# A change to a kernel

A Trainium2 kernel in Tile. Each change is traced through the code before it is run; then its result is given, and at the end why.

## The inputs

From the reference program:

~~~python
D_MODEL = 1024
BATCH = 1
SEQ = 256
DEPTH = 2
N_MIXERS = 2
N_Q_HEADS = 8
N_KV_HEADS = 2
HEAD_DIM = D_MODEL // N_Q_HEADS
Q_PER_KV = N_Q_HEADS // N_KV_HEADS
ROT_DIM = HEAD_DIM // 4
ROPE_THETA = 500000.0
WINDOW = 128
BLOCK = 128
D_RNN = 3 * D_MODEL // 2
N_RNN_BLOCKS = 16
RNN_BLOCK_W = D_RNN // N_RNN_BLOCKS
CONV_W = 4
CONV_LEFT = 2
LRU_C = 8.0
D_FF = 4 * D_MODEL
DN_ALPHA = (2.0 * DEPTH) ** 0.25
DN_BETA = (8.0 * DEPTH) ** -0.25
LN_EPS = 1e-5
ADA_INIT = 0.5
N_ATTN_LAYERS = (DEPTH + N_MIXERS - 1) // N_MIXERS
N_RNN_LAYERS = DEPTH // N_MIXERS
DEPTH_2 = 1
GRID_W = 64
CTX_LEN = 256
D_HY = D_MODEL // 4
D_HG = D_MODEL // 2
D_FN = D_MODEL // 4
D_MIX = D_HY + D_HG + D_FN
HY_ORDER = 2
HY_SHORT_CONV = 3
HY_BANDS = 16
HY_EMB_DIM = 1 + 2 * HY_BANDS
HY_FILTER_HIDDEN = 64
HY_DECAY_TARGET = 1e-2
HY_FAST_DECAY_PCT = 0.3
HY_SLOW_DECAY_PCT = 1.5
D_HY_PROJ = (HY_ORDER + 1) * D_HY
HG_HEAD_DIM = 128
HG_HEADS = D_HG // HG_HEAD_DIM
HG_CHUNK = 64
FN_GROUPS = 4
def setup_inputs(seed=0):
    out = dict(first_inputs(seed))
    for name, value in second_inputs(seed + 1).items():
        if name != "x":
            out[name + "_2"] = value
    return out
def setup_inputs(seed=0):
    import zlib
    import numpy as np
    out = dict(_drawn_inputs(seed))
    spreads = {}
    factors = {'attn_sinks': 8.0,
     'rnn_conv_b': 3.234,
     'rnn_b_a': 31.35,
     'rnn_b_x': 27.615,
     'ctx_2': 25.58,
     'c_ctx_2': 8.0,
     'hy_conv_b_2': 4.297,
     'hy_filt_b1_2': 2.976,
     'hy_filt_b2_2': 2.761,
     'hy_bias_2': 2.977,
     'hg_norm_g_2': 2.816,
     'fn_b_2': 8.0,
     'fn_norm_g_2': 2.697,
     'hy_filt_freq_2': 2.799,
     'hy_norm_g_2': 4.267}
    for name, (base, spread) in spreads.items():
        noise = np.random.default_rng([zlib.crc32(name.encode()), seed]).standard_normal(out[name].shape)
        drawn = base * np.exp(spread * noise) if base else spread * noise
        out[name] = __import__('jax').numpy.asarray(drawn.astype(out[name].dtype))
    for name, factor in factors.items():
        out[name] = (out[name] * factor).astype(out[name].dtype)
    return out
~~~

## The kernel

This version passes the check below. Parts that the changes do not touch are left out, as marked.

~~~python
import math
from contextlib import ExitStack
import numpy as np
import concourse.bass as bass
import concourse.tile as tile
from concourse import mybir
from concourse._compat import with_exitstack
F32 = mybir.dt.float32
F32R = mybir.dt.float32r
I32 = mybir.dt.int32
AF = mybir.ActivationFunctionType
OP = mybir.AluOpType
AX = mybir.AxisListType
PSUM = bass.MemoryType.PSUM
D = 1024
# ... lines 16 to 24 left out
def _consts():
# ... lines 26 to 80 left out
    fl = np.concatenate([np.cos(tl), np.sin(tl)], 1)
    c["c_fl"] = np.ascontiguousarray(fl.reshape(2, 128, 512).transpose(1, 0, 2), dtype=f)
# ... lines 83 to 93 left out
    c["c_hyz"] = np.ascontiguousarray(z.T)
    d = np.linspace(math.log(1e-2) / 1.5, math.log(1e-2) / 0.3, 256, dtype=f)
    dec = np.exp(-tt * np.abs(d)[None, :]).astype(f)
    c["c_dec"] = np.ascontiguousarray(dec.reshape(2, 128, 256).transpose(1, 0, 2))
# ... lines 98 to 105 left out
class Stream:
    def __init__(self, tc, stage, parts, depth, ahead):
        self.tc, self.nc, self.stage, self.parts = tc, tc.nc, stage, parts
        self.depth, self.ahead = depth, ahead
# ... lines 110 to 115 stand in the diff
        self.items.append((tag, ap, False, fn))
    def load_to(self, n):
        while self.loaded < min(n, len(self.items)):
            i = self.loaded
            tag, ap, split, fn = self.items[i]
            t = self.stage.tile([128, 2048], F32, name="stg")
            dst = t[:, :int(np.prod(ap.shape[1:]))]
            if len(ap.shape) == 3:
                dst = dst.rearrange("p (a b) -> p a b", a=ap.shape[1])
            elif len(ap.shape) == 4:
                dst = dst.rearrange("p (a b c) -> p a b c", a=ap.shape[1], b=ap.shape[2])
            self.nc.sync.dma_start(dst, ap)
            self.t[i] = t
            self.loaded += 1
    def split_to(self, n):
        nc = self.nc
        while self.split < min(n, len(self.items)):
            i = self.split
            if self.items[i][2]:
                t = self.t.pop(i)
                parts = []
                with ExitStack() as es:
                    for ins in self.hold:
                        es.enter_context(self.tc.issue_after(ins))
                    self.hold = []
                    size = int(np.prod(self.items[i][1].shape[1:]))
                    for q in range(2):
                        sl = slice(1024 * q, min(1024 * q + 1024, size))
                        w = sl.stop - sl.start
                        h = self.parts.tile([128, 1024], F32R, name="wh")[:, :w]
                        l = self.parts.tile([128, 1024], F32R, name="wl")[:, :w]
                        nc.scalar.activation(h, t[:, sl], AF.Copy)
                        nc.vector.tensor_sub(l, t[:, sl], h.bitcast(F32))
                        parts.append((h, l))
                sh = self.items[i][1].shape
                self.hl[i] = Block(parts, sh[1], 2048 // sh[1])
            self.split += 1
    def step(self, ahead=None):
        ahead = self.ahead if ahead is None else ahead
        i = self.pos
        self.load_to(i + self.depth)
        k, n = i + 1, 0
        while k < len(self.items) and n < ahead and k < i + self.depth:
            n += self.items[k][2]
            k += 1
        self.split_to(k)
# ... lines 162 to 168 stand in the diff
        while True:
            got = self.step(ahead)
            if got is not None:
                assert got[0] == tag, (got[0], tag)
                return got[1]
    def split_ahead(self):
        k = self.pos
        while k < len(self.items) and not self.items[k][2]:
# ... lines 177 to 179 left out
    def drain(self):
        while self.pos < len(self.items) and self.items[self.pos][3] is not None:
            self.step()
@with_exitstack
def tile_model(ctx: ExitStack, tc: tile.TileContext, A, out, dbg=None):
    nc = tc.nc
    PE, V, SC, GP = nc.tensor, nc.vector, nc.scalar, nc.gpsimd
    cst = ctx.enter_context(tc.tile_pool(name="cst", bufs=1))
    stage = ctx.enter_context(tc.tile_pool(name="stage", bufs=NSTAGE))
    parts = ctx.enter_context(tc.tile_pool(name="parts", bufs=NPART))
    res = ctx.enter_context(tc.tile_pool(name="res", bufs=3))
    sml = ctx.enter_context(tc.tile_pool(name="sml", bufs=2))
    def dump(name, ap):
        if dbg and name in dbg:
            dst = dbg[name]
            nc.sync.dma_start(dst, ap)
    W = Stream(tc, stage, parts, NSTAGE, 1)
# ... lines 197 to 226 left out
    csil = cst.tile([128, 3, 8], F32, name="csil")
    for i, (dst, col) in enumerate(((cS, 0), (cS2, 0), (cS2, 1))):
        silu_col(csil[:, i], craw[:, i])
        V.tensor_copy(dst[:, :, col], csil[:, i])
    def newton_rsqrt(y, v, iters=3):
        n = v.shape[1]
        t = sml.tile([128, 8], F32, name="nwt")
        ti = sml.tile([128, 8], I32, name="nwi")
        V.tensor_scalar(ti[:, :n], v.bitcast(I32), 1, None, op0=OP.logical_shift_right)
        V.tensor_scalar(y.bitcast(I32), ti[:, :n], -1.0, float(0x5F3759DF), op0=OP.mult, op1=OP.add)
        for _ in range(iters):
# ... lines 238 to 240 left out
    def rsqrt_col(y, v, eps):
        t = sml.tile([128, 4], F32, name="rqt")
        ti = sml.tile([128, 1], I32, name="rqi")
# ... lines 244 to 247 left out
        for _ in range(3):
            V.scalar_tensor_tensor(t[:, 2:3], y, t[:, 1:2], y, op0=OP.mult, op1=OP.mult)
            V.scalar_tensor_tensor(y, t[:, 2:3], 1.5, y, op0=OP.add, op1=OP.mult)
    def mm3(o, a, b, first, last):
        (ah, al), (bh, bl) = a, b
        PE.matmul(o, ah, bh, start=first, stop=False)
        PE.matmul(o, ah, bl, start=False, stop=False)
        PE.matmul(o, al, bh, start=False, stop=last)
    pes = ExitStack()
    psA = pes.enter_context(tc.tile_pool(name="psA", bufs=4, space=PSUM))
    psB = pes.enter_context(tc.tile_pool(name="psB", bufs=3, space=PSUM))
    psC = pes.enter_context(tc.tile_pool(name="psC", bufs=1, space=PSUM))
    def accb():
        return psA.tile([128, 512], F32, name="acc")
    def gen():
        return psB.tile([128, 512], F32, name="gen")
# ... lines 264 to 269 stand in the diff
        def step(kc, last):
            def fn(t):
                if kc == 0:
                    st["ps"] = psC.tile([128, 512], F32, name="adaps")
                tv = t.rearrange("p (k g n) -> p k g n", k=nk, g=4)
                for j in range(nk):
                    k = kc * nk + j
                    for g in range(4):
# ... lines 278 to 286 stand in the diff
            W.fill(key, ap, step(kc, kc == 8 // nk - 1))
    ADP = {}
    def ada_fill_v(key, col, wv, c0, n, fin):
        st = {}
        nk = 512 // n
        def step(kc, last):
            def fn(t):
                if kc == 0:
                    st["acc"] = ADP["pool"].tile([128, 4 * n], F32, name="adav")
                acc = st["acc"]
                tv = t.rearrange("p (k m) -> p k m", k=nk)
                for j in range(nk):
                    k = kc * nk + j
                    if k == 0:
                        V.tensor_scalar(acc, tv[:, j, :], col[:, k:k + 1], None, op0=OP.mult)
# ... lines 302 to 308 stand in the diff
            W.fill(key, ap, step(kc, kc == 8 // nk - 1))
    def sum_cols(acc, n):
        ps = gen()
        pv = ps[:, 0:8 * n].rearrange("p (k s) -> p k s", k=8)
        for s in range(n):
            for k in range(8):
                PE.matmul(pv[:, k, s:s + 1], acc[:, 1024 * s + k:1024 * s + 1024:8], one, start=True, stop=True)
# ... lines 316 to 322 stand in the diff
            PE.matmul(ps, one.to_broadcast([128, 128]), acc[:, sl], start=True, stop=True)
            V.scalar_tensor_tensor(dst[:, sl], ps, float(add), dst[:, sl], op0=OP.add, op1=OP.add)
        return dst
    def to_cols(R, row):
        ps = gen()
        pv = ps[:, 0:16].rearrange("p (k s) -> p k s", k=8)
        for r in range(2):
            for k in range(8):
                PE.matmul(pv[64 * r:64 * r + 64, k, :], R[:, k::8], ident[:, 32 * r + row::64], start=True, stop=True)
        return pv
    def row_of(g):
# ... lines 334 to 340 stand in the diff
            for q in range(per):
                PE.matmul(ps[:, q * n:(q + 1) * n], row_of(groups[j * per + q]), R[:, :n],
                          start=True, stop=True)
            sl = slice(512 * j, 512 * j + 512)
            V.scalar_tensor_tensor(dst[:, sl], ps, float(add), dst[:, sl], op0=OP.add, op1=OP.add)
        return dst
    def ln_rows(pool, i, j):
        g = pool.tile([128, D], F32, name="lng", bufs=1)
        b = pool.tile([128, D], F32, name="lnb", bufs=1)
        for t, n in ((g, "ln_g"), (b, "ln_b")):
            v = A[n][i, j]
            GP.dma_start(t, bass.AP(tensor=v.tensor, offset=v.offset, ap=[[0, 128], [1, D]]))
        return g, b
    gbc = cst.tile([128, 3, 2, 8], F32, name="gbc")
    for n, (i, j) in enumerate(((0, 0), (0, 1), (1, 0))):
        GP.dma_start(gbc[:, n, 0, :], A["ln_g"][i, j].rearrange("(p k) -> p k", k=8))
        GP.dma_start(gbc[:, n, 1, :], A["ln_b"][i, j].rearrange("(p k) -> p k", k=8))
    adb = cst.tile([128, 4, 2, 8], F32, name="adb")
    for n in range(4):
        b = A["ada_b"][n // 2, n % 2]
        GP.dma_start(adb[:, n], b[0:2048].rearrange("(s p k) -> p s k", s=2, k=8))
    adb2 = cst.tile([128, 4, 8], F32, name="adb2")
    for n, o in enumerate((0, 1024, 3072, 4096)):
        GP.dma_start(adb2[:, n], A["ada_b_2"][0, o:o + 1024].rearrange("(p k) -> p k", k=8))
    MOD = {}
    def ada1(i, j):
        wv = A["ada_w"][i, j].rearrange("(p k) n -> p k n", k=8)
        bv = A["ada_b"][i, j]
        idx = 2 * i + j
        def fin_ss(R, v=False):
# ... lines 371 to 391 left out
    ADA1 = {(i, j): ada1(i, j) for i in range(2) for j in range(2)}
    ss2 = cst.tile([128, 6, 8], F32, name="ss2")
    def ada2(third):
        wv = A["ada_w_2"][0].rearrange("(p k) n -> p k n", k=8)
        bv = A["ada_b_2"][0]
        def fin(R):
            for row in range(2):
                pv = to_cols(R, row)
                V.tensor_add(ss2[:, 2 * row], pv[:, :, 0], adb2[:, 0])
                V.scalar_tensor_tensor(ss2[:, 2 * row + 1], pv[:, :, 1], 1.0, adb2[:, 1], op0=OP.add, op1=OP.add)
                V.tensor_mul(ss2[:, 2 * row + 1], ss2[:, 2 * row + 1], nr[:, 0])
        def fin_v(acc):
            if third == 1:
                MOD["g2"] = gate_sums(acc[:, 0:1024], 0.0, bv[2048:3072])
                pv = sum_cols(acc[:, 1024:2048], 1)
                V.tensor_add(ss2[:, 4], pv[:, :, 0], adb2[:, 2])
            else:
                MOD["g5"] = gate_sums(acc[:, 1024:2048], 0.0, bv[5120:6144])
                pv = sum_cols(acc[:, 0:1024], 1)
                V.scalar_tensor_tensor(ss2[:, 5], pv[:, :, 0], 1.0, adb2[:, 3], op0=OP.add, op1=OP.add)
                V.tensor_mul(ss2[:, 5], ss2[:, 5], nr[:, 1])
        if third:
            return lambda: ada_fill_v("ada", csil[:, 1], wv, 2048 * third, 512, fin_v)
        return lambda: ada_fill("ada", cS2, wv, 0, 512, fin)
# ... lines 416 to 420 left out
    def collect(jobs):
        keep, W.items = W.items, []
        for j in jobs:
            j()
        got, W.items = W.items, keep
        return got
    def spread(n_main, emit, fl):
        done = 0
        for i in range(n_main):
            emit(i)
            want = len(fl) * (i + 1) // n_main
# ... lines 432 to 456 stand in the diff
        W.add("attn_out", wo[:, 2 * m:2 * m + 2, :])
    def mlp_items(i, fl):
        w1, w2 = kview("mlp_w1", i), rview("mlp_w2", i)
        order = []
        for b in range(17):
            if b < 16:
                order.append(("w1", w1[:, :, 256 * b:256 * b + 256]))
# ... lines 464 to 472 stand in the diff
        wo_ = rview("rnn_w_out", 0)
        order = []
        for g in range(5):
            if g < 4:
                for m in range(3 * g, 3 * g + 3):
                    order.append(("rnn_in", wi[:, :, :, m, :]))
            if g:
                for m in range(3 * g - 3, 3 * g):
# ... lines 481 to 488 stand in the diff
        if tag in ("i", "g"):
            for h in range(2):
                W.add(tag, w2v[:, 4 * h:4 * h + 4, c0:c0 + 512])
# ... lines 492 to 498 left out
    cols("hy", 0, 768)
# ... lines 500 to 554 left out
    def turn_split(pool, src, Asc, Bsc, hH, hL, c0, n=4):
        sv = src.rearrange("p (q k) -> p k q", k=8)
        for q in range(2):
            ps = gen()
            pv = ps.rearrange("p (k n) -> p k n", k=4)
            for k in range(4):
                PE.transpose(pv[:, k, :], sv[:, 4 * q + k, :], ident)
# ... lines 562 to 570 stand in the diff
        return act.tile([128, 8, 256], F32R, name="hH"), act.tile([128, 8, 256], F32R, name="hL")
    def residual(pool, yps, G, xo, xn):
        for t in range(2):
            r = pool.tile([128, D], F32, name="rr", bufs=2)
            st = sml.tile([128, 2, 6], F32, name="bst")
            mv = sml.tile([128, 2], F32, name="bmv")
            for h in range(2):
                sl = slice(512 * h, 512 * h + 512)
                V.tensor_mul(r[:, sl], yps[t][h], G[:, sl])
                V.scalar_tensor_tensor(r[:, sl], xo[:, t, sl], ALPHA, r[:, sl], op0=OP.mult, op1=OP.add)
                V.bn_stats(st[:, h, :], r[:, sl])
            V.bn_aggr(mv, st)
            rs = sml.tile([128, 4], F32, name="rstd")
# ... lines 584 to 586 left out
            SC.activation(xn[:, t, :], r, AF.Identity, bias=rs[:, 2:3], scale=rs[:, 0:1])
    late = []
    def run_late(ins):
        with tc.issue_after(ins.ins):
            while late:
                late.pop(0)()
# ... lines 593 to 596 left out
    def mm_rows(y, hH, hL, w, i, m, first, last):
        wh, wl = w(i)
        for t in range(2):
            ts = slice(128 * t, 128 * t + 128)
            for h in range(2):
                hs = slice(512 * h, 512 * h + 512)
# ... lines 603 to 608 left out
    def rms_of(src, dst):
        n = src.shape[1]
        w = min(n, 512)
        st = sml.tile([128, 2, 6], F32, name="bst")
        mv = sml.tile([128, 4], F32, name="bmv2")
# ... lines 614 to 616 left out
        with tc.high_priority():
            V.scalar_tensor_tensor(mv[:, 2:3], mv[:, 0:1], mv[:, 0:1], mv[:, 1:2], op0=OP.mult, op1=OP.add)
            rsqrt_col(dst, mv[:, 2:3], 1e-6)
    def bc_row(pool, name, ap, n):
        t = pool.tile([128, n], F32, name=name)
        GP.dma_start(t, bass.AP(tensor=ap.tensor, offset=ap.offset, ap=[[0, 128], [1, n]]))
        return t
    sks = ExitStack()
    sxs = ExitStack()
    sxp = sxs.enter_context(tc.tile_pool(name="sx", bufs=1, side="right", reuse_waits="tile"))
    skp = sks.enter_context(tc.tile_pool(name="sk", bufs=1, side="right", reuse_waits="tile"))
# ... lines 628 to 631 left out
    hps = ExitStack()
    HY = {}
    def hy_filters():
        hp = hps.enter_context(tc.tile_pool(name="hyf", bufs=1, side="right", reuse_waits="tile"))
        z = hp.tile([33, 256], F32, name="hyz")
        w1 = hp.tile([33, 64], F32, name="hw1")
        w2 = hp.tile([64, 64], F32, name="hw2")
        w3 = hp.tile([64, 1024], F32, name="hw3")
# ... lines 640 to 651 stand in the diff
        for i, w in enumerate((w1, w2)):
            yield
            ps = gen()
            PE.matmul(ps[:64, :256], w, cur, start=True, stop=True)
# ... lines 656 to 662 left out
            V.tensor_scalar(a, a, 3.1415925, -3.1415925, op0=OP.min, op1=OP.max)
            SC.activation(a, a, AF.Sin)
            cur = a
        yield
# ... lines 667 to 672 stand in the diff
                             dec[:, t:t + 1, :].to_broadcast([128, 2, 256]))
        for o in range(2):
            V.memset(h[0:1, 0, 2 * o + 1, :], 0.0)
        sm = hp.tile([128, 2, 2, 256], F32, name="hsm")
# ... lines 677 to 679 left out
        HY.update(fwd=fwd, sm=sm, df=h)
    def hy_dft():
        def src(s, t):
            return HY["df"][:, t, 0::2, :] if s else HY["sm"][:, t]
        fwd = HY["fwd"]
        for kc in range(2):
            if kc:
                yield
            for s in range(2):
                ps = gen()
                pv = ps.rearrange("p (o c) -> p o c", o=2)
                for t in range(2):
                    o = 256 * s + 128 * kc
                    PE.matmul(ps, fwd[:, t, o:o + 128], src(s, t), start=(t == 0), stop=(t == 1))
                if s == 0:
                    SC.activation(Kre[:, kc], pv, AF.Copy)
                    if kc == 0:
                        SC.activation(Krz, pv, AF.Copy)
                else:
                    SC.activation(Kim[:, kc], pv, AF.Copy)
        V.memset(Kim[0:1, 0], 0.0)
        yield
        ps = gen()
        for t in range(2):
            PE.matmul(ps[:1, :], fwd[:, t, 256:257], src(0, t), start=(t == 0), stop=(t == 1))
# ... lines 705 to 708 left out
    def attention():
        aes = ExitStack()
        ap = aes.enter_context(tc.tile_pool(name="attn", bufs=1, reuse_waits="tile"))
        sk = ap.tile([128, 8], F32, name="sk")
# ... lines 713 to 719 stand in the diff
        ies = ExitStack()
        ip = ies.enter_context(tc.tile_pool(name="ain", bufs=1, reuse_waits="tile"))
        xT = ip.tile([128, 8, 256], F32, name="xT")
        badd = ip.tile([128, 2, 8], F32, name="badd")
# ... lines 724 to 738 left out
        def modulate(c):
            R = ADA0.pop(c)
            ps = gen()
            for s in range(2):
                PE.matmul(ps[:, s:s + 1], R[:, 128 * s:128 * s + 128], one, start=True, stop=True)
            ab = sml.tile([128, 2], F32, name="ab0")
            V.tensor_add(ab, ps[:, 0:2], badd[:, :, c])
            v = ip.tile([128, 256], F32, name="v0", bufs=2)
            SC.activation(v, xT[:, c, :], AF.Identity, bias=ab[:, 0:1], scale=ab[:, 1:2])
            V.tensor_copy(hH[:, c, :], v)
            V.tensor_sub(hL[:, c, :], v, hH[:, c, :].bitcast(F32))
        def project(hy):
            W.step()
# ... lines 752 to 778 stand in the diff
            tm = aw.tile([128, 4, 4, 16], F32, name="rtm")
            cb = cosT[:, t:t + 1, :].to_broadcast([128, nh, 16])
            sb = sinT[:, t:t + 1, :].to_broadcast([128, nh, 16])
            V.tensor_mul(tm[:, 0, :nh], t1, cb)
# ... lines 783 to 787 left out
        def q_rows(ps):
            qn = []
            for t in range(2):
                q = aw.tile([128, 4, 128], F32, name="qn", bufs=4)
                SC.activation(q, ps[t].rearrange("p (h d) -> p h d", h=4), AF.Copy)
                rope(q, t, 4)
                qn.append(q)
            return qn
        def q_turn(qn):
            qT = aw.tile([128, 4, 256], F32, name="qT")
            for t in range(2):
                pt = gen()
                for h in range(4):
                    PE.transpose(pt[:, 128 * h:128 * h + 128], qn[t][:, h, :], ident)
                SC.activation(qT[:, :, 128 * t:128 * t + 128], pt.rearrange("p (h n) -> p h n", h=4), AF.Copy)
            return qT
        def scores(g, qT, t):
            sc = aw.tile([128, 4, 256], F32, name="sc")
            mx = aw.tile([128, 4, 4], F32, name="mx")
            for hp in range(2):
# ... lines 808 to 811 left out
                sl = slice(2 * hp, 2 * hp + 2)
                V.tensor_tensor(sc[:, sl, :], pv, amask[:, t:t + 1, :].to_broadcast([128, 2, 256]), OP.add)
                V.tensor_reduce(mx[:, 0, sl], sc[:, sl, :], axis=AX.X, op=OP.max)
# ... lines 815 to 819 left out
            for h in range(4):
                SC.activation(sc[:, h, :], sc[:, h, :], AF.Exp, bias=mx[:, 0, h:h + 1], scale=QSCALE,
# ... lines 822 to 828 left out
        def p_turn(sc, PT, t):
            for kt in range(2):
# ... lines 831 to 833 left out
                SC.activation(PT[:, kt, :, 128 * t:128 * t + 128], pt.rearrange("p (h n) -> p h n", h=4), AF.Copy)
        def ov(g, PT):
            for hp in range(2):
# ... lines 837 to 839 left out
                    for kt in range(2):
                        PE.matmul(pv[:, h, :], vN[:, kt, 128 * g:128 * g + 128], PT[:, kt, 2 * hp + h, :],
                                  start=(kt == 0), stop=(kt == 1))
# ... lines 843 to 852 stand in the diff
            return aw.tile([128, 2, 4, 256], F32, name="PT", bufs=1)
        hy = hy_filters()
# ... lines 855 to 860 stand in the diff
            SC.activation(k[:, 0:2, :], ps[t][:, 0:256].rearrange("p (h d) -> p h d", h=2), AF.Copy)
# ... lines 862 to 871 stand in the diff
                PE.transpose(pt[:, 128 * h:128 * h + 128], kn[t][:, h, :], ident)
            SC.activation(kT[:, :, 128 * t:128 * t + 128], pt[:, 0:256].rearrange("p (h n) -> p h n", h=2), AF.Copy)
        qT = [q_turn(qn[0])]
# ... lines 875 to 913 stand in the diff
    with tc.manual_schedule(engines={mybir.EngineType.PE}):
        y = attention()
    lnp = aes_act.enter_context(tc.tile_pool(name="lnp", bufs=1, reuse_waits="tile"))
    W.drain()
    W.split_ahead()
    def mlp(i, hH, hL, extra=None):
        mes = ExitStack()
        mp = mes.enter_context(tc.tile_pool(name="mlp", bufs=2, reuse_waits="tile"))
        ADP["pool"] = mes.enter_context(tc.tile_pool(name="adv", bufs=1, reuse_waits="tile"))
        y = [[accb(), accb()], [accb(), accb()]]
        hid = {}
        def up(b):
            w = W.next("w1")
            ps = gen()
            pv = ps.rearrange("p (m n) -> p m n", m=2)
            for m in range(2):
                for k in range(8):
                    mm3(pv[:, m, :], [u[:, 128 * m:128 * m + 128] for u in w(k)],
                        (hH[:, k, :], hL[:, k, :]), k == 0, k == 7)
            r = mp.tile([128, 512], F32, name="mr")
            H = mp.tile([128, 2, 256], F32R, name="mH")
            L = mp.tile([128, 2, 256], F32R, name="mL")
            SC.activation(r, ps, AF.Relu)
            ins = V.tensor_mul(r, r, r)
            Hf, Lf = H.rearrange("p m n -> p (m n)"), L.rearrange("p m n -> p (m n)")
            SC.activation(Hf, r, AF.Copy)
            V.tensor_sub(Lf, r, Hf.bitcast(F32))
            hid[b] = (H, L)
            return ins
        def down(bs):
# ... lines 944 to 955 stand in the diff
            ins = up(b)
            if b == 2:
                run_late(ins)
            if b == 8 and extra is not None:
# ... lines 960 to 964 left out
        W.drain()
        W.split_ahead()
        return y
    def post(y, i, j, nxt):
        with tc.tile_pool(name="post", bufs=1, reuse_waits="tile") as pp:
            residual(pp, y, MOD[i, j, "g"], x_nat, x_nat)
            hT = new_hT()
            ab = MOD[nxt]
# ... lines 973 to 978 stand in the diff
    hH, hL = post(y, 0, 0, (0, 1))
    lbt = cst.tile([128, 3, 8], F32, name="lbt")
    sp = cst.tile([128, 6, 24], F32, name="sp")
# ... lines 982 to 1012 left out
    for key, c0, c1 in (((0, 0), 0, 128), ((1, 0), 96, 128), ((1, 1), 0, 128), ((0, 1), 0, 64), ((2, 1), 64, 128),
                        ((2, 2), 0, 128), ((1, 2), 0, 32)):
# ... lines 1015 to 1017 left out
    bdp = bds.enter_context(tc.tile_pool(name="bd", bufs=1, reuse_waits="tile"))
# ... lines 1019 to 1024 left out
    def load_bd(g):
        for q, n in enumerate(("rnn_w_a", "rnn_w_x")):
            src = A[n][0].rearrange("d n i j -> i n d j")
            def put(key, p0, p1, c0, c1, b, i0, j0):
                o, k0, _ = SLOT[key]
# ... lines 1030 to 1044 left out
    hH, hL = post(y, 0, 1, (1, 0))
    def recurrent(hH, hL):
        es = ExitStack()
        rp = es.enter_context(tc.tile_pool(name="rnn", bufs=1, reuse_waits="tile"))
        rw = es.enter_context(tc.tile_pool(name="rnnw", bufs=2, reuse_waits="tile"))
# ... lines 1050 to 1056 left out
        def gin(g):
            xr[g] = rw.tile([128, 3, 256], F32, name="xr")
            ge[g] = rw.tile([128, 3, 256], F32, name="ge")
            for j in range(3):
# ... lines 1061 to 1081 left out
                ins = V.scalar_tensor_tensor(ge[g][:, j], s, 1.0, gg, op0=OP.add, op1=OP.mult)
            return ins
        def gates(g):
            hs = []
            for d in range(2):
# ... lines 1087 to 1089 left out
                for mt in range(3):
# ... lines 1091 to 1099 left out
                    SC.activation(ti[:, mt], pv[:, 1, :], AF.Tanh, bias=hb[:, 1, c:c + 1], scale=0.5)
                    SC.activation(aa[:, mt], tr[:, mt], AF.Exp, bias=sn4[:, c:c + 1], scale=sn4[:, c:c + 1])
                    SC.activation(tr[:, mt], tr[:, mt], AF.Tanh, bias=sp4[:, c:c + 1], scale=sp4[:, c:c + 1])
# ... lines 1103 to 1106 left out
                hs.append((aa, ti, tr))
            if g < 2:
                load_bd(g + 2)
            for d in range(2):
                h = hs[d][2]
                SC.activation(h, h, AF.Sqrt)
            for d in range(2):
                aa, ti, h = hs[d]
# ... lines 1115 to 1121 left out
            sq = [h for _, _, h in hs]
            a, b = sq
            V.tensor_add(a, a, b)
            V.scalar_tensor_tensor(a, a, 0.25, ge[g], op0=OP.mult, op1=OP.mult)
            H = rw.tile([128, 3, 256], F32R, name="yH", bufs=1)
            L = rw.tile([128, 3, 256], F32R, name="yL", bufs=1)
            SC.activation(H, a, AF.Copy)
# ... lines 1129 to 1155 stand in the diff
        return y
    y = recurrent(hH, hL)
    hH, hL = post(y, 1, 0, (1, 1))
    bds.close()
    ces = ExitStack()
    cp = ces.enter_context(tc.tile_pool(name="ctx", bufs=1, side="right", reuse_waits="tile"))
# ... lines 1162 to 1165 left out
    bp = cp.tile([128, 2, D], F32, name="bp")
    def forget(dst, d, hd):
        c = 4 * d + hd
        V.tensor_scalar(dst, dst, lbt[:, 1, c:c + 1], lbt[:, 0, c:c + 1], op0=OP.mult, op1=OP.add)
    def context_inputs():
        with tc.tile_pool(name="ctxi", bufs=1, side="right", reuse_waits="tile") as pj:
            for t in range(2):
                src = pj.tile([128, D], F32, name="xin")
                GP.dma_start(src, A["ctx_2"][0, 128 * t:128 * t + 128, :])
                rs = sml.tile([128, 1], F32, name="rs1")
                rms_of(src, rs)
                SC.activation(src, src, AF.Identity, scale=rs)
                turn_split(pj, src, ss2[:, 3], ss2[:, 2], H3, L3, 128 * t, 2)
        g, b = ln_rows(lnp, 1, 1)
        for t in range(2):
            GP.dma_start(bp[:, t], A["c_pos"][128 * t:128 * t + 128, :])
            V.tensor_add(bp[:, t], bp[:, t], b)
        return g
    def context_proj():
        wi = [W.next("i"), W.next("i", 0)]
        for t in range(2):
            ps = gen()
            ts = slice(128 * t, 128 * t + 128)
# ... lines 1189 to 1229 left out
    with tc.tile_pool(name="post", bufs=1, reuse_waits="tile") as pp:
# ... lines 1231 to 1242 left out
        return psa_.tile([128, 512], F32, name="acc")
# ... lines 1244 to 1249 left out
        for _ in main:
# ... lines 1251 to 1254 left out
    mq = mxs.enter_context(tc.tile_pool(name="mixo", bufs=1, reuse_waits="tile"))
# ... lines 1256 to 1258 left out
    with tc.tile_pool(name="x2p", bufs=2, reuse_waits="tile") as xp:
# ... lines 1260 to 1269 left out
    mp_ = mxs.enter_context(tc.tile_pool(name="mixt", bufs=1, reuse_waits="tile"))
# ... lines 1271 to 1273 left out
    def to_mix(pool, src, t, m0, cols):
        n = src.shape[1] // 128
        ps = gen()
        pv = ps.rearrange("p (m n) -> p m n", m=4)
# ... lines 1278 to 1282 left out
        sl = (slice(None), slice(m0, m0 + n), slice(128 * t, 128 * t + 128))
# ... lines 1284 to 1286 left out
    wp = m5.enter_context(tc.tile_pool(name="mixa", bufs=1, side="right", reuse_waits="tile"))
    fwd = wp.tile([128, 2, 512], F32, name="fwd")
# ... lines 1289 to 1298 left out
    fl = wp.tile([128, 2, 512], F32, name="fl")
# ... lines 1300 to 1364 left out
        AT = res.tile([128, D], F32, name="gate").rearrange("p (j n) -> p j n", j=2)
# ... lines 1366 to 1445 left out
    wp = m6.enter_context(tc.tile_pool(name="hgrn", bufs=1, side="right", reuse_waits="tile"))
# ... lines 1447 to 1451 left out
    def out_rows(w, i, m, t, first, last):
        wh, wl = w(i)
        ts = slice(128 * t, 128 * t + 128)
        for h in range(2):
            hs = slice(512 * h, 512 * h + 512)
            mm3(y[t][h], (MH[:, m, ts], ML[:, m, ts]), (wh[:, hs], wl[:, hs]), first, last)
    def values():
        for tag in ("i", "g"):
            wi = [W.next(tag), W.next(tag, 0)]
            for t in range(2):
                ps = gen()
                ts = slice(128 * t, 128 * t + 128)
# ... lines 1464 to 1482 left out
    def hgrn(p):
# ... lines 1484 to 1548 left out
        for t in range(2):
            ps = gen()
            for j in range(2):
                hd = 2 * p + j
                sl = slice(128 * hd, 128 * hd + 128)
                ts = slice(256 * j + 128 * t, 256 * j + 128 * t + 128)
# ... lines 1555 to 1579 left out
    ws = [W.next("out2"), W.next("out2", 0)]
# ... lines 1581 to 1584 left out
    with tc.tile_pool(name="x5p", bufs=2, reuse_waits="tile") as xp:
        for t in range(2):
            for h in range(2):
                sl = slice(512 * h, 512 * h + 512)
# ... lines 1589 to 1595 left out
    xp = mo.enter_context(tc.tile_pool(name="moe", bufs=1, reuse_waits="tile"))
# ... lines 1597 to 1605 left out
    Asc, Bsc = ss2[:, 5], ss2[:, 4]
    with tc.tile_pool(name="rtr", bufs=1, reuse_waits="tile") as rp:
        hv = rp.tile([128, 8, 256], F32, name="hv")
        for t in range(2):
# ... lines 1610 to 1614 left out
            for q in range(2):
# ... lines 1616 to 1619 left out
                for k in range(4):
                    kk = 4 * q + k
                    SC.activation(hv[:, kk, 128 * t:128 * t + 128], pv[:, k, :], AF.Identity,
                                  bias=Bsc[:, kk:kk + 1], scale=Asc[:, kk:kk + 1])
# ... lines 1624 to 1668 left out
        V.tensor_scalar(gr, gr, 0.5, None, op0=OP.is_lt)
        V.tensor_scalar(er, er, 1.5, None, op0=OP.is_lt)
# ... lines 1671 to 1691 left out
    gw = gws.enter_context(tc.tile_pool(name="moew", bufs=2, reuse_waits="tile"))
    def moe_pass(base, W):
        mes = ExitStack()
        pA = mes.enter_context(tc.tile_pool(name="mA", bufs=4, space=PSUM))
        pG = mes.enter_context(tc.tile_pool(name="mG", bufs=2, space=PSUM))
        pM = mes.enter_context(tc.tile_pool(name="mM", bufs=2, space=PSUM))
        acc = [[pA.tile([128, 512], F32, name="macc") for _ in range(2)] for _ in range(2)]
# ... lines 1699 to 1703 left out
        G, HG, HID, Y = {}, {}, {}, {}
        def mi():
            return pM.tile([128, 512], F32, name="mmi")
        def gather(p):
# ... lines 1708 to 1717 left out
            for q in range(4):
# ... lines 1719 to 1721 left out
                for k in range(2):
# ... lines 1723 to 1727 left out
                    SC.activation(v[:, k, :], pv[:, k, :], AF.Identity,
                                  bias=Bsc[:, kk:kk + 1], scale=Asc[:, kk:kk + 1])
# ... lines 1730 to 1733 left out
        def up(e):
            gH, gL = HG[e // 2]
            sl = slice(128 * (e % 2), 128 * (e % 2) + 128)
# ... lines 1737 to 1745 left out
            hid = gw.tile([128, 512], F32, name="mhid")
# ... lines 1747 to 1749 left out
        def turn(e):
            hid = HID.pop(e)
# ... lines 1752 to 1755 left out
            hH = gw.tile([128, 4, 128], F32R, name="mhH")
# ... lines 1757 to 1762 left out
            ws = sml.tile([128, 1], F32, name="mws")
# ... lines 1764 to 1768 left out
        def down(e):
            hH, hL, ws, st = HID.pop(e)
# ... lines 1771 to 1773 left out
            for h in range(2):
                ps = mi()
                hs = slice(512 * h, 512 * h + 512)
# ... lines 1777 to 1800 left out
        for t in range(2):
            for h in range(2):
                sl = slice(512 * h, 512 * h + 512)
# ... lines 1804 to 1815 left out
    ow = mo.enter_context(tc.tile_pool(name="ow", bufs=2, reuse_waits="tile"))
# ... lines 1817 to 1847 left out
~~~

## The check

Each version is built for the chip and then run in the instruction-level simulator with its race detector on. The run must end, and the outputs must be finite and agree with the reference within bounds. A version can fail by a data race, a semaphore race, a deadlock, NaN or inf, wrong values, a read of memory that it has not written, or a refusal by the build. The simulator fills memory that was never written with NaN and refuses most reads of bytes that still belong to an earlier tile. Tile gives a tile its slot at its first write; tiles of one tag take their slots in the order in which the code first writes them, while other ready work may be reordered; a deadlock over slots is found when the kernel is built. The race detector takes semaphore waits and drains, with what follows from them, as order. Queue order serves between TensorE's matmuls and transposes, except in the row-tile case below; on another engine it does not order a compute instruction's write after an earlier compute instruction's read, whatever the distance. It also counts as data races, when nothing orders them, two engines on one PSUM bank and 32-partition quadrant, reads included; two matmuls from different row tiles of one tiling mode into one bank and quadrant; and two Pool instructions in which different Q7 cores both read or both write the same 16 partitions, the cores being counted from each operand's start partition. A wait on an engine's compute instruction covers its earlier compute instructions. Most reads of SBUF or PSUM bytes last written under another tensor's name are refused, padding included.

## Change 1, to the kernel above

~~~diff
--- before.py
+++ after.py
@@ -110,6 +110,7 @@
         self.items, self.t, self.hl = [], {}, {}
         self.loaded = self.split = self.pos = 0
         self.hold = []
+        self.holdv = []
     def add(self, tag, ap):
         self.items.append((tag, ap, True, None))
     def fill(self, tag, ap, fn):
@@ -162,7 +163,11 @@
         self.pos += 1
         it = self.items[i]
         if it[3] is not None:
-            it[3](self.t.pop(i))
+            with ExitStack() as es:
+                for ins in self.holdv:
+                    es.enter_context(self.tc.issue_after(ins))
+                self.holdv = []
+                it[3](self.t.pop(i))
             return None
         return it[0], self.hl.pop(i)
     def next(self, tag, ahead=None):
@@ -264,6 +269,13 @@
     nr = cst.tile([128, 2, 8], F32, name="nr")
     GP.dma_start(nr[:, 0], A["norm1_g_2"][0].rearrange("(p k) -> p k", k=8))
     GP.dma_start(nr[:, 1], A["norm2_g_2"][0].rearrange("(p k) -> p k", k=8))
+    FIN = {"keep": False, "jobs": []}
+    def finish(job=None):
+        if job is not None:
+            FIN["jobs"].append(job)
+        if job is None or not FIN["keep"]:
+            while FIN["jobs"]:
+                FIN["jobs"].pop(0)()
     def ada_fill(key, cs, wv, c0, n, fin):
         st = {}
         nk = 512 // n
@@ -278,9 +290,9 @@
                         PE.matmul(st["ps"][32 * g:32 * g + 32, :n], cs[:, k, :], tv[:, j, g, :],
                                   start=(k == 0), stop=(k == 7))
                 if last:
-                    R = sml.tile([128, 512], F32, name="adaR")
+                    R = sml.tile([128, 512], F32, name="adaR", bufs=1)
                     V.tensor_copy(R[:, :n], st["ps"][:, :n])
-                    fin(R)
+                    finish(lambda: fin(R))
             return fn
         for kc in range(8 // nk):
             ap = wv[:, kc, c0:c0 + 2048] if nk == 1 else wv[:, nk * kc:nk * kc + nk, c0:c0 + 4 * n]
@@ -302,7 +314,7 @@
                     else:
                         V.scalar_tensor_tensor(acc, tv[:, j, :], col[:, k:k + 1], acc, op0=OP.mult, op1=OP.add)
                 if last:
-                    fin(acc)
+                    finish(lambda: fin(acc))
             return fn
         for kc in range(8 // nk):
             ap = wv[:, kc, c0:c0 + 2048] if nk == 1 else wv[:, nk * kc:nk * kc + nk, c0:c0 + 4 * n]
@@ -316,7 +328,7 @@
         return pv
     def gate_sums(acc, add, ap):
         dst = res.tile([128, D], F32, name="gate")
-        GP.dma_start(dst, bass.AP(tensor=ap.tensor, offset=ap.offset, ap=[[0, 128], [1, D]]))
+        nc.sync.dma_start(dst, bass.AP(tensor=ap.tensor, offset=ap.offset, ap=[[0, 128], [1, D]]))
         for j in range(2):
             ps = gen()
             sl = slice(512 * j, 512 * j + 512)
@@ -334,7 +346,7 @@
         return ident[:, 32 * g:32 * g + 1].to_broadcast([128, 128])
     def gate_rows(R, n, groups, add, ap):
         dst = res.tile([128, D], F32, name="gate")
-        GP.dma_start(dst, bass.AP(tensor=ap.tensor, offset=ap.offset, ap=[[0, 128], [1, D]]))
+        nc.sync.dma_start(dst, bass.AP(tensor=ap.tensor, offset=ap.offset, ap=[[0, 128], [1, D]]))
         for j in range(len(groups) * n // 512):
             ps = gen()
             per = 512 // n
@@ -432,25 +444,31 @@
             W.items.extend(fl[done:want])
             done = want
     ADA0 = {}
+    VCH = ()
     def ada0(c):
         def fn(t):
             tv = t.rearrange("p (j n) -> p j n", j=8)
+            if c in VCH:
+                R = sml.tile([128, 256], F32, name="adaQ")
+                V.tensor_scalar(R, tv[:, 0, :], csil[:, 0, 0:1], None, op0=OP.mult)
+                for j in range(1, 8):
+                    V.scalar_tensor_tensor(R, tv[:, j, :], csil[:, 0, j:j + 1], R, op0=OP.mult, op1=OP.add)
+                ADA0[c] = R
+                return
             ps = psC.tile([128, 512], F32, name="adaps")
             for j in range(8):
                 g = j % 4
                 PE.matmul(ps[32 * g:32 * g + 32, :256], cS[:, j, :], tv[:, j, :], start=(j < 4), stop=(j >= 4))
-            R = sml.tile([128, 512], F32, name="adaR")
+            R = sml.tile([128, 512], F32, name="adaR", bufs=1)
             V.tensor_copy(R[:, :256], ps[:, :256])
             ADA0[c] = R
         ap = A["ada_w"][0, 0][:, 0:2048].rearrange("(p j) (s c n) -> c p j s n", j=8, s=2, n=128)[c]
         W.fill("ada", ap, fn)
     wv, wo = rview("attn_w_in", 0), rview("attn_w_out", 0)
-    for k in range(-2, 8):
-        if k >= 0:
-            W.add("attn_in", wv[:, k, :])
-        if k + 2 < 8:
-            ada0(k + 2)
-    fl = collect([ADA1[0, 0][1], ADA1[0, 1][0]])
+    for k in range(8):
+        ada0(k)
+        W.add("attn_in", wv[:, k, :])
+    fl = collect([ADA1[0, 1][0], ADA1[0, 0][3]])
     for m in range(4):
         n0, n1 = ((0, 6), (6, 8), (8, 10), (10, 12))[m]
         W.items.extend(fl[n0:n1])
@@ -464,9 +482,9 @@
             if b:
                 order.append(("w2", w2[:, 2 * b - 2:2 * b, :]))
         spread(len(order), lambda k: W.add(*order[k]), fl)
-    fl = collect([ADA1[0, 1][3], *ADA1[1, 0][2:], *ADA1[1, 1][2:]])
+    fl = collect([ADA1[0, 1][3], *ADA1[1, 0][2:], ADA1[1, 1][3]])
     mlp_items(0, fl)
-    rest = collect([ada2(0)])
+    rest = collect([ADA1[1, 1][0], ada2(0)])
     W.items.extend(rest[:4])
     def rnn_items(fl):
         wi = kview("rnn_w_in", 0).rearrange("p k (two m n) -> p k two m n", two=2, n=128)
@@ -481,8 +499,8 @@
                     if m % 2 == 0:
                         order.append(("rnn_out", wo_[:, m:m + 2, :]))
         spread(len(order), lambda k: W.add(*order[k]), fl)
-    rnn_items([])
-    W.items.extend(rest[4:])
+    rnn_items(rest[4:12])
+    W.items.extend(rest[12:])
     mlp_items(1, collect([ada2(1), ada2(2)]))
     w2v = kview("w_in_2", 0)
     def cols(tag, c0, n):
@@ -562,9 +580,12 @@
             sl = (slice(None), slice(4 * q, 4 * q + 4), slice(c0, c0 + 128))
             v = pool.tile([128, 4, 128], F32, name="tv", bufs=n)
             for k in range(4):
-                SC.activation(v[:, k, :], pv[:, k, :], AF.Identity,
-                              bias=Bsc[:, 4 * q + k:4 * q + k + 1], scale=Asc[:, 4 * q + k:4 * q + k + 1])
-            V.tensor_copy(hH[sl], v)
+                a, b = Asc[:, 4 * q + k:4 * q + k + 1], Bsc[:, 4 * q + k:4 * q + k + 1]
+                if k % 2:
+                    V.tensor_scalar(v[:, k, :], pv[:, k, :], a, b, op0=OP.mult, op1=OP.add)
+                else:
+                    SC.activation(v[:, k, :], pv[:, k, :], AF.Identity, bias=b, scale=a)
+            SC.activation(hH[sl], v, AF.Copy)
             last = V.tensor_sub(hL[sl], v, hH[sl].bitcast(F32))
         return last.ins
     def new_hT():
@@ -640,12 +661,12 @@
         dec = hp.tile([128, 2, 256], F32, name="dec")
         col = hp.tile([64, 4], F32, name="hcol")
         fwd = hp.tile([128, 2, 512], F32, name="fwdf")
-        GP.dma_start(z, A["c_hyz"])
-        GP.dma_start(w1, A["hy_filt_w1_2"][0])
-        GP.dma_start(w2, A["hy_filt_w2_2"][0])
-        GP.dma_start(w3, A["hy_filt_w3_2"][0])
-        GP.dma_start(dec, A["c_dec"])
-        GP.dma_start(fwd, A["c_fwd"])
+        nc.sync.dma_start(z, A["c_hyz"])
+        nc.sync.dma_start(w1, A["hy_filt_w1_2"][0])
+        nc.sync.dma_start(w2, A["hy_filt_w2_2"][0])
+        nc.sync.dma_start(w3, A["hy_filt_w3_2"][0])
+        nc.sync.dma_start(dec, A["c_dec"])
+        nc.sync.dma_start(fwd, A["c_fwd"])
         for i, n in enumerate(("hy_filt_b1_2", "hy_filt_b2_2", "hy_filt_freq_2")):
             GP.dma_start(col[:, i:i + 1], A[n][0].rearrange("(p o) -> p o", o=1))
         cur = z
@@ -667,6 +688,8 @@
         h = hp.tile([128, 2, 4, 256], F32, name="hh")
         for t in range(2):
             for q in range(2):
+                if t or q:
+                    yield
                 ps = gen()
                 PE.matmul(ps, cur[:, 128 * t:128 * t + 128], w3[:, 512 * q:512 * q + 512], start=True, stop=True)
                 V.tensor_mul(h[:, t, 2 * q:2 * q + 2, :], ps.rearrange("p (a c) -> p a c", a=2),
@@ -713,7 +736,7 @@
         v = A["attn_sinks"][0]
         GP.dma_start(sk, bass.AP(tensor=v.tensor, offset=v.offset, ap=[[0, 128], [1, 8]]))
         amask = ap.tile([128, 2, 256], F32, name="amask")
-        GP.dma_start(amask, A["c_amask"])
+        nc.sync.dma_start(amask, A["c_amask"])
         kT = ap.tile([128, 2, 256], F32, name="kT")
         vN = ap.tile([128, 2, 256], F32, name="vN")
         hH, hL = new_hT()
@@ -752,27 +775,31 @@
             turn_in()
             kv = [gen(), gen()]
             modulate(0)
-            W.step()
-            modulate(1)
             qa = [[accb(), accb()], [accb(), accb()]]
             for c in range(8):
                 w = W.next("attn_in")
-                if c < 6:
-                    W.step()
                 (qh, ql), (kh, kl) = w.parts
                 def rows(ps, t, wh, wl):
                     ts = slice(128 * t, 128 * t + 128)
                     mm3(ps, (hH[:, c, ts], hL[:, c, ts]), (wh, wl), c == 0, c == 7)
+                if 0 < c < 7:
+                    W.step()
                 for t in range(2):
                     rows(kv[t], t, kh, kl)
+                if c == 0:
+                    W.step()
+                if c < 7:
+                    modulate(c + 1)
                 for g in range(2):
                     sl = slice(512 * g, 512 * g + 512)
                     for t in range(2):
                         rows(qa[g][t], t, qh[:, sl], ql[:, sl])
-                    if g == 0 and c < 6:
-                        modulate(c + 2)
-                if c in (1, 4, 6):
-                    next(hy, None)
+                if c == 1:
+                    next(hy)
+                if c in (3, 5, 6):
+                    next(hy)
+                if c == 6:
+                    next(hy)
             return kv, qa
         def rope(x, t, nh):
             t1, t2 = x[:, :, 0:16], x[:, :, 16:32]
@@ -843,10 +870,10 @@
                 sl = slice(4 * g + 2 * hp, 4 * g + 2 * hp + 2)
                 SC.activation(oH[:, sl, :], pv, AF.Copy)
                 V.tensor_sub(oL[:, sl, :], pv, oH[:, sl, :].bitcast(F32))
-        def rows_of(w, m, t):
+        def rows_of(w, m, t, hh=(0, 1)):
             wh, wl = w(m % 2)
             ts = slice(128 * t, 128 * t + 128)
-            for h in range(2):
+            for h in hh:
                 hs = slice(512 * h, 512 * h + 512)
                 mm3(y[t][h], (oH[:, m, ts], oL[:, m, ts]), (wh[:, hs], wl[:, hs]), m == 0, m == 7)
         def new_PT():
@@ -855,6 +882,7 @@
         ps, qa = project(hy)
         ies.close()
         aw = aes.enter_context(tc.tile_pool(name="attw", bufs=2, reuse_waits="tile"))
+        ADP["pool"] = aes.enter_context(tc.tile_pool(name="adv", bufs=1, reuse_waits="tile"))
         kn = []
         for t in range(2):
             k = aw.tile([128, 4, 128], F32, name="qn", bufs=4)
@@ -862,10 +890,11 @@
             SC.activation(vN[:, t, :], ps[t][:, 256:512], AF.Copy)
             rope(k[:, 0:2, :], t, 2)
             kn.append(k)
+        next(hy)
+        qn = [q_rows(qa[0])]
         next(hy, None)
-        qn = [q_rows(qa[0])]
+        FIN["keep"] = True
         dft = hy_dft()
-        next(dft)
         for t in range(2):
             pt = gen()
             for h in range(2):
@@ -875,39 +904,49 @@
         qn.append(q_rows(qa[1]))
         W.step()
         S00 = scores(0, qT[0], 0)
+        W.step()
         S01 = scores(0, qT[0], 1)
-        next(dft)
         W.step()
         qT.append(q_turn(qn[1]))
         W.step()
-        W.step()
+        next(dft)
         PT = new_PT()
         p_turn(S00, PT, 0)
         S10 = scores(1, qT[1], 0)
+        W.step()
+        W.step()
         p_turn(S01, PT, 1)
         oH, oL = new_hT()
         y = [[accb(), accb()], [accb(), accb()]]
         ws = [W.next("attn_out")]
-        next(dft, None)
         ov(0, PT)
         S11 = scores(1, qT[1], 1)
-        ws.append(W.next("attn_out"))
         for m in range(2):
             for t in range(2):
                 rows_of(ws[0], m, t)
+        W.drain()
+        ws.append(W.next("attn_out"))
         PT = new_PT()
         p_turn(S10, PT, 0)
         for t in range(2):
             rows_of(ws[1], 2, t)
+        finish()
+        W.drain()
         ws.append(W.next("attn_out"))
         p_turn(S11, PT, 1)
         for t in range(2):
             rows_of(ws[1], 3, t)
+        W.drain()
         ws.append(W.next("attn_out", 0))
+        FIN["keep"] = False
+        finish()
         ov(1, PT)
         for t in range(2):
-            for m in range(4, 8):
-                rows_of(ws[m // 2], m, t)
+            for h in range(2):
+                for m in range(4, 8):
+                    rows_of(ws[m // 2], m, t, (h,))
+        for _ in dft:
+            pass
         aes.close()
         return y
     channel_loads()
@@ -944,12 +983,12 @@
             ws = [W.next("w2", 0 if b == 15 else None) for b in bs]
             for t in range(2):
                 ts = slice(128 * t, 128 * t + 128)
-                for b, w in zip(bs, ws):
-                    H, L = hid[b]
-                    for k in range(2):
-                        wh, wl = w(k)
-                        for h in range(2):
-                            hs = slice(512 * h, 512 * h + 512)
+                for h in range(2):
+                    hs = slice(512 * h, 512 * h + 512)
+                    for b, w in zip(bs, ws):
+                        H, L = hid[b]
+                        for k in range(2):
+                            wh, wl = w(k)
                             mm3(y[t][h], (H[:, k, ts], L[:, k, ts]), (wh[:, hs], wl[:, hs]),
                                 b == 0 and k == 0, b == 15 and k == 1)
         for b in range(16):
@@ -973,6 +1012,7 @@
             for t in range(2):
                 ins = turn_split(pp, x_nat[:, t, :], ab[:, 0], ab[:, 1], hT[0], hT[1], 128 * t)
         W.hold = [ins]
+        W.holdv = [ins]
         g, b = ln_rows(lnp, i, j)
         late.append(lambda: affine(x_nat, g, b))
         return hT
@@ -1129,27 +1169,26 @@
             V.tensor_sub(L, a, H.bitcast(F32))
             yT[g] = (H, L)
         cur = {}
-        def gout(g, ts_):
+        def gout(g):
             H, L = yT[g]
             for m in range(3 * g, 3 * g + 3):
-                if m % 2 == 0 and ts_[0] == 0:
+                if m % 2 == 0:
                     cur[m // 2] = W.next("rnn_out", 0 if m == 10 else None)
+            order = [(m, t, h) for m in range(3 * g, 3 * g + 3) for t in range(2) for h in range(2)]
+            if g == 3:
+                order.sort(key=lambda o: o[1:])
+            for m, t, h in order:
                 wh, wl = cur[m // 2](m % 2)
-                for t in ts_:
-                    ts = slice(128 * t, 128 * t + 128)
-                    for h in range(2):
-                        hs = slice(512 * h, 512 * h + 512)
-                        mm3(y[t][h], (H[:, m - 3 * g, ts], L[:, m - 3 * g, ts]), (wh[:, hs], wl[:, hs]),
-                            m == 0, m == 11)
+                ts, hs = slice(128 * t, 128 * t + 128), slice(512 * h, 512 * h + 512)
+                mm3(y[t][h], (H[:, m - 3 * g, ts], L[:, m - 3 * g, ts]), (wh[:, hs], wl[:, hs]), m == 0, m == 11)
         for g in range(4):
             ins = gin(g)
             if g == 1:
                 run_late(ins)
             gates(g)
             if g:
-                gout(g - 1, (0, 1))
-        for t in range(2):
-            gout(3, (t,))
+                gout(g - 1)
+        gout(3)
         es.close()
         W.drain()
         W.split_ahead()
~~~

### Trace

1. Hunks in order.
- `Stream`: new `holdv`; fills run under `issue_after`.
- `finish`/`FIN`: `fin` can be deferred.
- `adaR` becomes `bufs=1` in both printed places.
- `gate_sums`, `gate_rows`, the `hyf` constants and `amask` load from `nc.sync`.
- `ada0` gets a dead branch (`VCH = ()`). Item order becomes ada0(k), attn_in k.
- Fill lists are redistributed among attention, mlp 0 and rnn.
- `turn_split`: odd `k` on Vector, the `hH` copy on ScalarE.
- `hy_filters`: three more yields.
- `project` and the tail of attention are re-interleaved; new pool `adv`.
- Loop orders change in `rows_of`, `down` and `gout`. `post` sets `W.holdv`.

2. Item order in `project`. The step before `turn_in()` runs ada0(0), and `modulate(0)` pops it. At c=0, `next` takes attn_in 0, the step after the kv rows runs ada0(1), then `modulate(1)`. At c=3, the step runs ada0(4), then `modulate(4)`. At c=6, the step runs ada0(7), then `modulate(7)`. At c=7 there is only attn_in 7. `rows` at c always reads an `hH[:, c]` that `modulate(c)` wrote one trip earlier, or before the loop for c=0.

3. Can one `adaR` slot hold up there? R for c+1 is first written after `modulate(c)`'s matmuls on R have been issued in code. The PE order runs ada0(c+1), kv rows, modulate(c+1). The Vector copy into the slot needs only modulate(c)'s matmuls and ada0(c+1)'s own, which are earlier on PE. No cycle.

4. Generator counts. Yields of `hy`: two in the `i` loop, one after it, and three in the t,q loop: six. Calls: c=1, 3, 5, 6, 6 make five; `next(hy)` after `kn` reaches the sixth yield, so no StopIteration. `next(hy, None)` runs t=1,q=1 and `HY.update`. The earlier four calls for three yields show that no unseen yield remains. `dft` takes kc=0 on `next(dft)`, and `for _ in dft` finishes it before `aes.close()`. `HY` is filled before either.

5. `gen` slots (three). In `project`, kv holds two from c=0. The third passes from modulate(c+1) to each `hy` matmul in turn; each is evacuated by Vector or ScalarE without needing later PE work. After `kn` the two kv slots free. PE is in manual order, and no third holder remains open across another `gen()` in the printed lines. The `scores`, `p_turn` and `ov` PSUM lines are partly left out.

6. Fills in attention. With n=512, nk=1 gives 8 items; the gate with 1024 columns gives 4. The split (0,6),(6,8),(8,10),(10,12) fits 12. Six `W.step()` calls consume fills 0–5, so `W.next("attn_out")` gets block 0. The first `W.drain()` runs fills 6 and 7, where kc=7 copies R and queues its job. The second drains 8 and 9, the third 10 and 11, whose job waits. Each following `next` meets attn_out. Lines 371 to 391, the fin bodies, are left out, but index 0 and index 3 were both already used.

7. Is the deferred R overwritten before `fin(R)`? The only `adaR` writers are ada0 (all eight done) and the next ada_fill finish. Between the first drain and the first `finish()` come attn_out 1, `p_turn(S10)` and rows; none writes `adaR`. The lambda captures the call's own local R, so late binding is harmless. The second `finish()` runs the gate's job before `aes.close()` and before `post` reads `MOD[0,0,"g"]`.

8. `ADP["pool"]` is set right after `aw`, before fill 8 allocates `adav` ([128,1024], 4 KiB). `aes.close()` comes after its last reader. One `adaR` slot of 2 KiB goes away, so growth is about 2 KiB in attention; the total cannot be formed since NSTAGE and NPART are left out.

9. Could a gate DMA on sync block the weight loads that its own slot needs? `res` has three slots. Gates in order: (0,0) in attention; (0,1),(1,0),(1,1) in mlp 0; g2 and g5 in mlp 1. The fourth needs (0,0), read in `post(y,0,0)` before mlp 0. g2 and g5 need (0,1) and (1,0), read in the posts before mlp 1. All readers precede, so no cycle through sync forms. The Trainium skill's DMA page reserves casts and accumulates for GpSimd's queue; the gate loads are plain float32 broadcasts, and the printed constants are float32. `c_amask`'s construction is left out.

10. Rnn fills. `rest` is 8 items of (1,1)[0] and 8 of ada2(0). The first four run at mlp 0's drain. The next eight are spread in rnn, so (1,1) ss completes before `post(y, 1, 0, (1, 1))`. ada2(0) starts on `psC` only after that copy. These are PE fills, so the closed `adv` pool is not touched. `keep` is False, so `fin` runs at once.

11. `turn_split`. ScalarE (even k) and Vector (odd k) both read one PSUM bank. Is this a bank conflict? The PSUM page of the Trainium skill counts read against read as a collision, but both reads go through the one tile `ps`, and Tile serializes a same-bank pair of engines within a tensor. `tensor_scalar` has one PSUM tensor and two float32 SBUF [P,1] scalars: legal. It computes pv*a+b, as the activation does. `v` slices are disjoint, and `hH` waits for all four.

12. `holdv`. `ins` is the last Vector `tensor_sub` of `turn_split`, traced before any fill that takes the edge. Edges point to earlier work, and `ins` needs no fill that takes the edge. No cycle.

13. Accumulation orders. `rows_of`: each y[t][h] sees m=0..3, then 4..7; start at m=0, stop at 7. `down`: each (t,h) sees b then k, start b=0,k=0. `gout`: for g=0, m=0,2 fetch cur[0], cur[1]; g=1 keeps cur[1] for m=3 and fetches cur[2]; g=3 uses cur[4], then cur[5], and the sort keeps m ascending within (t,h). The fetch order agrees with `rnn_items`. The groups of y are in separate banks, so `start` clears nobody else's bits.

14. Part slots. `gout(0)` needs two blocks alive, four `wh` and four `wl`; a lookahead split may wait for cur[0]'s rows, which do not depend on that split. In attention, the lookahead split of attn_out 3 can likewise wait for ws[1], whose m=3 rows need `oH`, `oL`, ws[1] and the PE work written before them, but not that split. No cycle is shown.

15. Weighing. No fault follows from the printed lines. The riskiest new access is the deferred `fin(R)` on a one-slot `adaR`; it is closed by `finish()` standing before any other `adaR` writer. Next is the two-engine read of one bank, closed by Tile's same-bank ordering. Unseen space totals and unseen PSUM lines leave some risk. The forecast is a pass.

Verdict before the run: it passes the check (chance of passing: 80 in 100).

### Result

The version passed the check.

## Why change 1 passed

A near version deadlocked:

~~~text
DeadlockException: Deadlock detected!
Tile adaps_3662 (needed by I-3663, InstMatmult from kernel.py::290) is waiting for a slot of tag 'adaps' (without tag= or offset=, a tile's tag is its name) of pool 'psC' (bufs=1); all of that tag's slots are held by adaps_3188.
Tile gate_6843 (needed by I-6844, InstDMACopy from kernel.py::331) is waiting for a slot of tag 'gate' (without tag= or offset=, a tile's tag is its name) of pool 'res' (bufs=3); all of that tag's slots are held by gate_2883, gate_3170, gate_6030.
[cut]
~~~

From that version to this one:

~~~diff
--- before.py
+++ after.py
@@ -485,5 +485,5 @@
     fl = collect([ADA1[0, 1][3], *ADA1[1, 0][2:], ADA1[1, 1][3]])
     mlp_items(0, fl)
-    rest = collect([ada2(0)])
+    rest = collect([ADA1[1, 1][0], ada2(0)])
     W.items.extend(rest[:4])
     def rnn_items(fl):
@@ -500,6 +500,6 @@
                         order.append(("rnn_out", wo_[:, m:m + 2, :]))
         spread(len(order), lambda k: W.add(*order[k]), fl)
-    rnn_items(collect([ADA1[1, 1][0]]))
-    W.items.extend(rest[4:])
+    rnn_items(rest[4:12])
+    W.items.extend(rest[12:])
     mlp_items(1, collect([ada2(1), ada2(2)]))
     w2v = kview("w_in_2", 0)
~~~

The easiest place to break is the one-slot `psC` pool. `ada_fill` opens its accumulator at `if kc == 0:` and keeps it through the fill whose `last` copies it into `adaR`, so two such groups that interleave in the stream can deadlock.

`rest = collect([ADA1[1, 1][0], ada2(0)])` keeps them apart. Each group has 8 fills: `rest[:4]` is the first half of (1,1), `rest[4:12]` its second half followed by the first four of `ada2(0)`, and `rest[12:]` the last four. `ada2(0)` opens its tile only after (1,1) has copied.

The near version queued four `ada2(0)` fills, then `rnn_items(collect([ADA1[1, 1][0]]))`, then `rest[4:]`. The message fits: `adaps_3662` waits for the only slot, held by `adaps_3188`, likely the half-done `ada2(0)` group whose last fills come later in the stream. The `gate_6843` line is likely a consequence.

The rule is the message's: all slots of a tag held means a wait. In the kernel before the change `rnn_items([])` put no other `adaps` fill between the halves.

On a chip. No chip run of this version is shown, and a pass in the simulator leaves that open.

The trace in hindsight. The pass was reached for a sound reason. Step 10 decided it: "ada2(0) starts on `psC` only after that copy", which is exactly the order the near version breaks. No step that the verdict rests on is found false; only the PE order in step 3 is wrong at c=0, where the kv rows come before ada0(1), as step 2 has it, and this changes nothing. Recounted: six yields of `hy` against six `next` calls before the final `next(hy, None)`; six steps for fills 0 to 5, then drains of two each; `rest` cut 4, 8, 4. The pass settles the doubts on space totals and the one-slot `adaR`. Steps 5, 6, 8, 9 and 14 rested partly on left-out lines.

To carry over. When a change reorders streamed fills that accumulate into a one-slot PSUM tag, list the fills in stream order and check that each group's last fill and its evacuating copy come before another group's first fill.
